# A change to a kernel

A Trainium2 kernel in raw Bass. Each change is traced through the code before it is run; then its result is given, and at the end why.

## The inputs

From the reference program:

~~~python
D_MODEL = 1024
BATCH = 1
SEQ = 256
DEPTH = 1
DEC_BATCH = 1
DEC_SEQ = 1024
PAST_LEN = 256
GRID_W = 64
D_ATT = 512
N_HEADS_ATT = 8
HEAD_DIM = 64
WIN_H = 8
WIN_W = 16
BAND_W = 2 * WIN_W
ATT_QBLOCK = 128
ATT_SCALE = HEAD_DIM ** -0.5
NEG_INF = -1e30
D_RG = 512
N_RG_BLOCKS = 8
RG_BLOCK = D_RG // N_RG_BLOCKS
CONV_W = 4
CONV_PAD_L = 2
CONV_PAD_R = 1
RG_C = 8.0
D_IN = 3 * D_ATT + 2 * D_RG
D_MIX = D_ATT + D_RG
N_KEYS = 128
N_EXPERTS = N_KEYS * N_KEYS
PEER_HEADS = 8
PEER_D_KEY = 256
PEER_D_HALF = PEER_D_KEY // 2
PEER_TOPK = 16
PEER_CHUNK = 128
RMS_EPS = 1e-6
kernel_name = "hybrid_natten_rglru_peer_diffusion_step"
_drawn_inputs = setup_inputs
def setup_inputs(seed: int = 0) -> dict:
    key = jax.random.key(seed)
    ks = jax.random.split(key, 26)
    nrm = lambda k, shape, s: jax.random.normal(k, shape, jnp.float32) * s
    lam_u = jax.random.uniform(ks[18], (DEPTH, 2, D_RG), jnp.float32, minval=0.9, maxval=0.999)
    return {
        "x_prompt": nrm(ks[0], (BATCH, SEQ, D_MODEL), 1.0),
        "x_sample": nrm(ks[1], (DEC_BATCH, DEC_SEQ, D_MODEL), 1.0),
        "c": nrm(ks[2], (DEC_BATCH, D_MODEL), 1.0),
        "cache_k": nrm(ks[3], (DEC_BATCH, DEPTH, PAST_LEN, N_HEADS_ATT, HEAD_DIM), 1.0),
        "cache_v": nrm(ks[4], (DEC_BATCH, DEPTH, PAST_LEN, N_HEADS_ATT, HEAD_DIM), 1.0),
        "state_rglru": nrm(ks[5], (DEC_BATCH, DEPTH, 2, D_RG), 0.5),
        "c_ctx": nrm(ks[6], (D_MODEL,), 1.0),
        "w_mod": nrm(ks[7], (DEPTH, D_MODEL, 6 * D_MODEL), 0.5 * D_MODEL ** -0.5),
        "b_mod": nrm(ks[8], (DEPTH, 6 * D_MODEL), 0.02),
        "norm_mix_w": 1.0 + nrm(ks[9], (DEPTH, D_MODEL), 0.02),
        "w_in": nrm(ks[10], (DEPTH, D_MODEL, D_IN), D_MODEL ** -0.5),
        "rpb": nrm(ks[11], (DEPTH, N_HEADS_ATT, 2 * WIN_H - 1, 2 * WIN_W - 1), 0.1),
        "conv_w": nrm(ks[12], (DEPTH, CONV_W, D_RG), CONV_W ** -0.5),
        "conv_b": nrm(ks[13], (DEPTH, D_RG), 0.02),
        "rg_w_a": nrm(ks[14], (DEPTH, 2, N_RG_BLOCKS, RG_BLOCK, RG_BLOCK), RG_BLOCK ** -0.5),
        "rg_b_a": nrm(ks[15], (DEPTH, 2, D_RG), 0.02),
        "rg_w_i": nrm(ks[16], (DEPTH, 2, N_RG_BLOCKS, RG_BLOCK, RG_BLOCK), RG_BLOCK ** -0.5),
        "rg_b_i": nrm(ks[17], (DEPTH, 2, D_RG), 0.02),
        "rg_lambda": jnp.log(lam_u) - jnp.log1p(-lam_u),
        "w_out": nrm(ks[19], (DEPTH, D_MIX, D_MODEL), D_MIX ** -0.5),
        "norm_ffn_w": 1.0 + nrm(ks[20], (DEPTH, D_MODEL), 0.02),
        "peer_w_q": nrm(ks[21], (DEPTH, D_MODEL, PEER_HEADS * PEER_D_KEY), D_MODEL ** -0.5),
        "peer_sub_keys": nrm(ks[22], (DEPTH, 2, N_KEYS, PEER_D_HALF), PEER_D_HALF ** -0.5),
        "peer_u": nrm(ks[23], (DEPTH, N_EXPERTS, D_MODEL), D_MODEL ** -0.5),
        "peer_v": nrm(ks[24], (DEPTH, N_EXPERTS, D_MODEL), 0.5),
        "norm_f_w": 1.0 + nrm(ks[25], (D_MODEL,), 0.02),
    }
def setup_inputs(seed=0):
    import zlib
    import numpy as np
    out = dict(_drawn_inputs(seed))
    spreads = {}
    factors = {'cache_k': 3.426,
     'cache_v': 2.861,
     'state_rglru': 6.07,
     'norm_mix_w': 2.859,
     'rpb': 8.0,
     'rg_b_a': 8.0,
     'rg_b_i': 6.837,
     'norm_ffn_w': 4.646,
     'norm_f_w': 2.803}
    for name, (base, spread) in spreads.items():
        noise = np.random.default_rng([zlib.crc32(name.encode()), seed]).standard_normal(out[name].shape)
        drawn = base * np.exp(spread * noise) if base else spread * noise
        out[name] = __import__('jax').numpy.asarray(drawn.astype(out[name].dtype))
    for name, factor in factors.items():
        out[name] = (out[name] * factor).astype(out[name].dtype)
    return out
~~~

## The kernel

This version passes the check below. Parts that the changes do not touch are left out, as marked.

~~~python
from contextlib import ExitStack
import numpy as np
import concourse.bass as bass
from concourse import mybir
FP32 = mybir.dt.float32
FP32R = mybir.dt.float32r
U32 = mybir.dt.uint32
I32 = mybir.dt.int32
ALU = mybir.AluOpType
ACT = mybir.ActivationFunctionType
AX = mybir.AxisListType.X
P = 128
D = 1024
KD = D // P
LATENT, CONTEXT = 1024, 256
T = LATENT + CONTEXT
TILES = T // P
LATENT_TILES = LATENT // P
DENSE_TILES, GATHER_TILES = 6, 4
CHUNKS = ((0, 512), (512, 512), (1024, 256))
SLAB = 512
HEADS, HD = 8, 64
GRID_W, WIN_H, WIN_W = 64, 8, 16
ROW_OFFSETS = 2 * WIN_H
# ... lines 25 to 28 left out
RG_TILES = 4
N_KEYS = 128
PEER_HEADS = 8
TOPK = 16
# ... lines 33 to 35 left out
class Chain:
    def __init__(self, engine, semaphore):
        self.engine, self.semaphore, self.n = engine, semaphore, 0
    def step(self, instruction):
        instruction.then_inc(self.semaphore, 1)
        self.n += 1
    def wait(self):
        self.engine.wait_ge(self.semaphore, self.n)
    def link(self, instruction):
        self.step(instruction)
        self.wait()
    def reset(self):
        self.engine.sem_clear(self.semaphore)
        self.n = 0
class Scope:
    def __init__(self, nc, stage):
        self.nc, self.stage, self.stack, self.semaphores = nc, stage, ExitStack(), []
    def __enter__(self):
        return self
    def __exit__(self, *error):
        return self.stack.__exit__(*error)
    def sb(self, name, shape, dtype=FP32):
        return self.stack.enter_context(self.nc.sbuf_tensor(f"{self.stage}_{name}", shape, dtype))
    def psum(self, name, shape):
        return self.stack.enter_context(self.nc.psum_tensor(f"{self.stage}_{name}", shape, FP32))
    def sem(self, name):
        semaphore = self.stack.enter_context(self.nc.semaphore(f"{self.stage}_{name}"))
        self.semaphores.append(semaphore)
        return semaphore
    def block(self, clear=False):
        if clear:
            self.stack.callback(self.clear_semaphores)
        return self.stack.enter_context(self.nc.Block())
    def clear_semaphores(self):
        for semaphore in self.semaphores:
            self.nc.sync.sem_clear(semaphore)
def constants_and_modulation(nc, io, keep, scratch):
    RING = 3
# ... lines 74 to 81 left out
        slab = s.sb("slab", [P, RING, KD, SLAB])
        gate = s.sb("gate", [P, 2, 2, D])
        col_ps = [s.psum(f"col_ps{n}", [P, SLAB]) for n in range(2)]
        gate_ps = [s.psum(f"gate_ps{n}", [P, SLAB]) for n in range(4)]
        small_in = s.sem("small_in")
        slab_in = [s.sem(f"slab_in{n}") for n in range(RING)]
# ... lines 88 to 94 left out
        own = s.sem("own_vector")
        own_pool = s.sem("own_pool")
        gate_out = s.sem("gate_out")
        block = s.block(clear=True)
# ... lines 99 to 115 left out
        def _(pool):
            c = Chain(pool, own_pool)
            c.link(nc.gpsimd.memset(keep["ident"][:, :], 0.0))
            c.link(nc.gpsimd.affine_select(out=keep["ident"][:, :], in_=keep["ident"][:, :],
                                           compare_op=ALU.not_equal, fill=1.0, base=0,
                                           pattern=[[-1, P]], channel_multiplier=1))
            c.link(nc.gpsimd.iota(keep["iota_int"][:, :], pattern=[[1, P]], base=0, channel_multiplier=0))
            c.link(nc.gpsimd.tensor_copy(keep["iota"][:, :], keep["iota_int"][:, :]))
        @block.scalar
        def _(act):
            act.wait_ge(small_in, 80)
            nc.scalar.activation(silu[:, :, :], cond[:, :, :], ACT.Silu).then_inc(silu_ready, 1)
# ... lines 128 to 179 left out
def input_norm(nc, io, keep, hT):
    with Scope(nc, "norm") as s:
# ... lines 182 to 187 left out
        ps = [s.psum(f"ps{n}", [P, KD, P]) for n in range(2)]
# ... lines 189 to 196 left out
        own = s.sem("own_vector")
        block = s.block()
# ... lines 199 to 203 left out
        def _(sp):
            def load(i, _):
                for j in range(2):
                    sp.wait_ge(xn_ready, 2 * i)
                    sp.dma_start(x[:, j, :], io["x"][2 * i + j]).then_inc(x_in[j], 16)
            pairs(sp, load)
        @block.scalar
        def _(act):
            act.wait_ge(eps_ready, 1)
            def body(i, _):
                c = Chain(act, own_act)
                for j in range(2):
                    act.wait_ge(x_in[j], 16 * i + 16)
                    c.link(nc.scalar.activation(square[:, j, :], x[:, j, :], ACT.Square, accum_out=total[:, j:j + 1]))
                    nc.scalar.activation(total[:, j:j + 1], total[:, j:j + 1], ACT.Sqrt, scale=1.0 / D,
                                         bias=eps[:, 0:1]).then_inc(root_ready, 1)
# ... lines 220 to 228 left out
        def _(pe):
            def body(i, _):
                for j in range(2):
                    pe.wait_ge(xn_ready, 2 * i + j + 1)
                    pe.wait_ge(placed, 2 * i)
                    for k in range(KD):
                        last = nc.tensor.transpose(ps[j][:, k, :], xn[:, j, k * P:(k + 1) * P], keep["ident"][:, :])
                    last.then_inc(turned, 1)
            pairs(pe, body)
        @block.vector
        def _(dve):
            nc.vector.memset(eps[:, :], EPS).then_inc(eps_ready, 1)
            def body(i, cnd):
                for j in range(2):
                    dve.wait_ge(root_ready, 2 * i + j + 1)
                    nc.vector.reciprocal(rstd[:, j:j + 1], total[:, j:j + 1]).then_inc(rstd_ready, 1)
                for j in range(2):
                    dve.wait_ge(turned, 2 * i + j + 1)
                    for k in range(KD):
                        last = nc.vector.tensor_scalar(
                            hT[:, k, bass.ts(2 * i + j, P)], ps[j][:, k, :], keep["factor"][:, 0, k, cnd:cnd + 1],
# ... lines 250 to 356 stand in the diff
        decays_ready = s.sem("decays_ready")
        ratio_ready = s.sem("ratio_ready")
        root_ready = s.sem("root_ready")
# ... lines 360 to 483 stand in the diff
        q_own = s.sb("q_own", [P, HEADS, P])
        score = s.sb("score", [P, 2, SPAN + PAST])
        prob = s.sb("prob", [P, 2, SPAN + PAST])
        probT = s.sb("probT", [P, 2, 7, P])
        low = s.sb("low", [P, HEADS])
        total = s.sb("total", [P, HEADS])
        share = s.sb("share", [P, HEADS])
# ... lines 491 to 511 left out
        own = s.sem("own_vector")
        block = s.block()
# ... lines 514 to 526 left out
        def _(sp):
            sp.dma_start(k_ctx[:, :, :], io["k_ctxT"]).then_inc(ctx_in, 16)
            sp.dma_start(v_ctx[:, :, :], io["v_ctx"].rearrange("l p n -> p l n")).then_inc(ctx_in, 16)
            sp.wait_ge(bias_ready, 1)
            for half in range(2):
                sp.dma_start(bias[half * 64:half * 64 + 64, :, half:half + 15, :], io["rel_bias"]).then_inc(bias_in, 16)
        @block.gpsimd
        def _(pool):
# ... lines 535 to 538 left out
            pool.sem_inc(bias_ready, 1)
            nc.gpsimd.memset(q_own[:, :, :], 0.0).then_inc(zeroed, 1)
            pool.wait_ge(bias_in, 32)
            rows = HEADS * ROW_OFFSETS
# ... lines 543 to 549 left out
            pool.sem_inc(bias_ready, 1)
            pool.wait_ge(s_taken, 4 * HEADS)
# ... lines 552 to 554 left out
            pool.sem_inc(bias_ready, 1)
        @block.tensor
        def _(pe):
            pe.wait_ge(ctx_in, 32)
            def body(n, b, key0, _, width, __):
                pe.wait_ge(q_ready, n + 1)
                keys = parts(width)
                def scores(h):
                    pe.wait_ge(s_taken, 8 * n + h - 1) if h >= 2 else pe.wait_ge(s_taken, 8 * n)
# ... lines 564 to 571 stand in the diff
                    pe.wait_ge(prob_ready, 8 * n + h + 1)
                    pe.wait_ge(probT_ready, 8 * n + h)
                    for i, (at, w) in enumerate(keys):
                        last = nc.tensor.transpose(t_ps[0:w, i * P:(i + 1) * P], prob[:, h % 2, at:at + w],
                                                   keep["ident"][:, :])
# ... lines 577 to 607 left out
        def _(act):
            def body(n, b, key0, _, width, __):
                full = width + PAST
                keys = parts(width)
                def exp(h):
# ... lines 613 to 615 left out
                    nc.scalar.activation(prob[:, h % 2, 0:full], score[:, h % 2, 0:full], ACT.Exp,
                                         bias=low[:, h:h + 1], accum_out=total[:, h:h + 1]).then_inc(prob_ready, 1)
# ... lines 618 to 636 left out
                nc.scalar.activation(catT[:, 0:4, bass.ds(b * P, P)], a_ps[:, :].rearrange("p (j q) -> p j q", q=P),
                                     ACT.Copy).then_inc(att_placed, 1)
            tiles(act, body)
        @block.vector
        def _(dve):
            dve.wait_ge(zeroed, 1)
            def body(n, b, key0, offset, width, generation):
                c = Chain(dve, own)
# ... lines 645 to 651 stand in the diff
                if width:
                    dve.wait_ge(bias_ready, 1 + generation)
                for h in range(HEADS):
                    dve.wait_ge(s_made, 8 * n + h + 1)
                    dve.wait_ge(prob_ready, 8 * n + h - 1) if h >= 2 else dve.wait_ge(prob_ready, 8 * n)
                    if width:
                        c.step(nc.vector.tensor_tensor(
# ... lines 659 to 663 left out
                    dve.sem_inc(s_taken, 1)
# ... lines 665 to 670 left out
                nc.vector.tensor_tensor(att[:, :].rearrange("p (h d) -> p h d", h=HEADS),
                                        o_ps[:, :].rearrange("p (h d) -> p h d", h=HEADS),
                                        share[:, :].unsqueeze(2).broadcast_to([P, HEADS, HD]),
                                        ALU.mult).then_inc(att_ready, 1)
# ... lines 675 to 678 left out
def out_projection(nc, io, keep, catT, scratch):
    with Scope(nc, "out") as s:
# ... lines 681 to 693 left out
        w_in = s.sem("w_in")
# ... lines 695 to 707 left out
        own = s.sem("own_vector")
        block = s.block()
# ... lines 710 to 751 left out
                        last = nc.tensor.transpose(t_ps[j][:, k, :], xn[:, j, k * P:(k + 1) * P], keep["ident"][:, :])
# ... lines 753 to 758 left out
            def copy(i):
                for j in range(2):
                    act.wait_ge(projected, 2 * i)
                    nc.scalar.activation(cat[:, j, :, :], catT[:, :, bass.ds((2 * i + j) * P, P)], ACT.Copy)\
                      .then_inc(cat_ready, 1)
# ... lines 764 to 806 left out
    SLABS = PEER_HEADS // 2
# ... lines 808 to 810 left out
        slab = s.sb("slab", [P, 2, KD, SLAB])
# ... lines 812 to 832 left out
        slab_in = [s.sem(f"slab_in{n}") for n in range(2)]
        slab_done = [s.sem(f"slab_done{n}") for n in range(2)]
# ... lines 835 to 845 left out
        e_ready = s.sem("e_ready")
# ... lines 847 to 851 left out
        own = s.sem("own_vector")
        block = s.block()
# ... lines 854 to 1071 left out
def place_weights(nc, io, keep, scratch, first, second, weight, tiles):
    BATCH, BATCHES = 4, 4
    STEP = BATCH * BATCHES
    with Scope(nc, "place") as s:
        mine = s.sb("mine", [P, 3, P])
        cols = s.sb("cols", [P, 3, P])
# ... lines 1078 to 1080 left out
        ps = [s.psum(f"ps{n}", [P, SLAB]) for n in range(BATCHES)]
# ... lines 1082 to 1085 left out
        made = s.sem("made")
        placed = s.sem("placed")
        stored = [s.sem(f"stored{n}") for n in range(2)]
        own = s.sem("own_vector")
        block = s.block()
# ... lines 1091 to 1126 left out
        def _(pool):
            def body(t, j, m, before):
                for b in range(BATCHES):
                    at = m * STEP + b * BATCH
                    pool.wait_ge(hot_ready, BATCHES * before + b + 1)
                    nc.gpsimd.tensor_tensor(
                        hot[:, b, 0, :, :], hot[:, b, 0, :, :],
                        cols[:, 2, bass.ds(at, BATCH)].unsqueeze(2).broadcast_to([P, BATCH, N_KEYS]),
                        ALU.mult).then_inc(left_ready, 1)
            walk(pool, None, body)
# ... lines 1137 to 1141 left out
                    last = nc.tensor.transpose(turn_ps[:, n * P:(n + 1) * P], mine[:, n, :], keep["ident"][:, :])
# ... lines 1143 to 1153 left out
        def _(act):
            def start(t, j, i):
                act.wait_ge(stored[j], 16 * i)
            def body(t, j, m, before):
                for b in range(BATCHES):
                    act.wait_ge(made, BATCHES * before + b + 1 + BATCHES)
                    nc.scalar.activation(grid[j][:, :, bass.ds(m * STEP + b * BATCH, BATCH)],
                                         ps[b][:, :].rearrange("p (t n) -> p n t", t=BATCH), ACT.Copy)\
                      .then_inc(placed, 1)
            walk(act, start, body)
        @block.sync
        def _(sp):
            g = scratch["g"].rearrange("b a t -> a b t")
            with sp.Fori(0, tiles // 2) as i:
                for j in range(2):
                    sp.wait_ge(placed, (2 * i + j + 1) * per_tile + BATCHES)
                    sp.dma_start(g[:, :, bass.ds((2 * i + j) * P, P)], grid[j][:, :, :]).then_inc(stored[j], 16)
            for j in range(2):
                sp.wait_ge(stored[j], 16 * (tiles // 2))
def experts(nc, io, scratch, expert_id, share):
    ROUNDS, PAIR = N_KEYS // 2, 2
    TOK = DENSE_TILES * P
    HALF = TOK // 2
    BATCH, RING = 8, 4
    PER_TILE = SLOTS // BATCH
    with Scope(nc, "exp") as s:
        xT = [s.sb(f"xT_{n}", [P, KD, TOK], FP32R) for n in ("hi", "lo")]
        u = [s.sb(f"u_{n}", [P, 2, KD, P], FP32R) for n in ("hi", "lo")]
        v = [s.sb(f"v_{n}", [P, 2, PAIR, D], FP32R) for n in ("hi", "lo")]
        w = [s.sb(f"w_{n}", [P, 2, PAIR, TOK], FP32R) for n in ("hi", "lo")]
        acc = s.sb("acc", [P, DENSE_TILES, D])
# ... lines 1185 to 1195 left out
        gelu = s.sb("gelu", [P, 2, BATCH])
# ... lines 1197 to 1223 left out
        gelu_ready = s.sem("gelu_ready")
# ... lines 1225 to 1228 left out
        block = s.block()
# ... lines 1230 to 1403 left out
        def _(dve):
# ... lines 1405 to 1417 left out
            def body(r, parity, tile):
# ... lines 1419 to 1466 left out
                D, X = dot_product, add_row
# ... lines 1468 to 1482 left out
def final_norm(nc, io, scratch):
    with Scope(nc, "last") as s:
# ... lines 1485 to 1493 left out
        w_in = s.sem("w_in")
# ... lines 1495 to 1501 left out
        own = s.sem("own_vector")
        block = s.block()
# ... lines 1504 to 1508 left out
        def _(sp):
            sp.dma_start(norm_w[:, :], io["norm_f"].partition_broadcast(P)).then_inc(w_in, 16)
            sp.dma_start(gate[:, :, :], scratch["gate"][1]).then_inc(w_in, 16)
# ... lines 1512 to 1521 left out
            for j in range(2):
                sp.wait_ge(y_out[j], 16 * TILES // 2)
        @block.scalar
        def _(act):
            act.wait_ge(x2_ready, 1)
            def body(i, _):
                c = Chain(act, own_act)
                for j in range(2):
                    act.wait_ge(x2_ready, 2 * i + j + 2)
                    c.link(nc.scalar.activation(square[:, :], f[:, j, :], ACT.Square, accum_out=total[:, j:j + 1]))
                    nc.scalar.activation(total[:, j:j + 1], total[:, j:j + 1], ACT.Sqrt, scale=1.0 / D,
                                         bias=eps[:, 0:1]).then_inc(root_ready, 1)
                c.reset()
            pairs(act, body)
        @block.vector
        def _(dve):
            nc.vector.memset(eps[:, :], EPS).then_inc(x2_ready, 1)
            dve.wait_ge(w_in, 32)
            def body(i, cnd):
                c = Chain(dve, own)
                for j in range(2):
# ... lines 1543 to 1545 left out
                    nc.vector.tensor_tensor(f[:, j, :], f[:, j, :], x1[:, j, :], ALU.add).then_inc(x2_ready, 1)
                for j in range(2):
# ... lines 1548 to 1550 left out
                    nc.vector.scalar_tensor_tensor(y[:, j, :], f[:, j, :], rstd[:, j:j + 1], norm_w[:, :],
                                                   ALU.mult, ALU.mult).then_inc(y_ready, 1)
                c.reset()
            pairs(dve, body)
def program(nc, io, stop=99):
    scratch = {name: nc.dram_tensor(f"scratch_{name}", shape, FP32).ap() for name, shape in SCRATCH.items()}
    with Scope(nc, "keep") as s:
        keep = {
            "ident": s.sb("ident", [P, P]),
# ... lines 1560 to 1563 left out
        }
        constants_and_modulation(nc, io, keep, scratch)
        if stop <= 1: return
# ... lines 1567 to 1579 stand in the diff
            out_projection(nc, io, keep, catT, scratch)
            if stop <= 6: return
        with Scope(nc, "peer") as r:
            expert_id = r.sb("expert_id", [P, GATHER_TILES * SLOTS], I32)
            share = r.sb("share", [P, GATHER_TILES * SLOTS])
            with Scope(nc, "routes") as q:
                first = q.sb("first", [P, TILES * PEER_HEADS // 2, 2 * TOPK])
# ... lines 1587 to 1599 left out
    arrays, io = laid_out(inputs), {}
    for name, a in arrays.items():
        io[name] = nc.dram_tensor(f"in_{name}", a.shape, mybir.dt.from_np(a.dtype), kind="ExternalInput").ap()
    for name, shape in OUTPUTS.items():
        io[name] = nc.dram_tensor(f"out_{name}", shape, FP32, kind="ExternalOutput").ap()
# ... lines 1605 to 1611 left out
def laid_out(inputs):
    a = {k: np.asarray(x) for k, x in inputs.items()}
    def columns(rows):
        rows = np.atleast_2d(rows)
        return np.ascontiguousarray(rows.reshape(rows.shape[0], -1, P).transpose(2, 0, 1))
    w_in = a["w_in"][0].reshape(D, 5, 512)
    blocks = np.zeros((RG_TILES, P, 4, P), np.float32)
    for n, w in enumerate((a["rg_w_a"][0, 0], a["rg_w_i"][0, 0], a["rg_w_a"][0, 1], a["rg_w_i"][0, 1])):
        for b in range(8):
            at = 64 * (b % 2)
# ... lines 1622 to 1625 left out
    toeplitz = rpb[:, :, k_col - q_col + GRID_W - 1]
    out = {
        "x": np.concatenate([a["x_sample"][0], a["x_prompt"][0]]).reshape(TILES, P, D),
        "cond": np.ascontiguousarray(columns(np.stack([a["c"][0], a["c_ctx"]])).transpose(0, 2, 1)),
        "w_mod": a["w_mod"][0],
        "b_mod": a["b_mod"][0],
# ... lines 1632 to 1638 stand in the diff
        "rg_blocks": blocks,
        "rg_cols": columns(np.concatenate([a["conv_w"][0], a["conv_b"], a["rg_b_a"][0], a["rg_b_i"][0],
                                           a["rg_lambda"][0], a["state_rglru"][0, 0]])),
        "w_out": a["w_out"][0],
        "w_q": a["peer_w_q"][0],
        "keysT": np.ascontiguousarray(a["peer_sub_keys"][0].transpose(2, 0, 1)),
# ... lines 1645 to 1650 left out
~~~

## The check

Each version is built for the chip and then run in the instruction-level simulator with its race detector on. The run must end, and the outputs must be finite and agree with the reference within bounds. A version can fail by a data race, a semaphore race, a deadlock, NaN or inf, wrong values, a read of memory that it has not written, or a refusal by the build. The simulator fills memory that was never written with NaN and refuses most reads of bytes that still belong to an earlier tile.

## Change 1, to the kernel above

~~~diff
--- before.py
+++ after.py
@@ -250,107 +250,45 @@
                             keep["mod_cols"][:, 0, k, cnd:cnd + 1], ALU.mult, ALU.add)
                     last.then_inc(placed, 1)
             pairs(dve, body)
-def input_projection(nc, io, hT, fused, v):
+RG = dict(conv=0, conv_bias=4, bias_a=5, bias_i=7, lam=9, state=11, decay=13, decay_neg=15)
+RG_ROWS, RG_ALL = 13, 17
+X0, Y0, Q0, K0 = 1, 5, 9, 13
+def projection_and_rg_lru(nc, io, keep, hT, fused, v):
     w_in = io["w_in"].rearrange("(j p) n -> p j n", p=P)
+    segments = ((0, LATENT), (LATENT, CONTEXT))
+    HALF = SLAB // 2
+    SLABS, SLOTS_PER_SLAB = 4, 8
+    PRODUCTS = 4 * len(CHUNKS)
+    V_UNITS = 2 * TILES
     with Scope(nc, "proj") as s:
-        slab = s.sb("slab", [P, 2, KD, SLAB])
+        slab = [s.sb(f"slab{n}", [P, KD, HALF]) for n in range(2)]
         k_out = s.sb("k_out", [P, 2, SLAB])
-        ps = [s.psum(f"ps{n}", [P, SLAB]) for n in range(6)]
-        slab_in = [s.sem(f"slab_in{n}") for n in range(2)]
-        slab_done = [s.sem(f"slab_done{n}") for n in range(2)]
-        made = s.sem("made")
-        taken = [s.sem("taken_act"), s.sem("taken_dve")]
-        v_made = s.sem("v_made")
-        v_taken = s.sem("v_taken")
-        stored = s.sem("stored")
-        block = s.block()
-        VK = TILES + 2
-        @block.sync
-        def _(sp):
-            with sp.Fori(0, 2) as a:
-                for n in range(2):
-                    sp.wait_ge(slab_done[n], a)
-                    sp.dma_start(slab[:, n, :, :], w_in[:, :, bass.ts(2 * a + n, SLAB)]).then_inc(slab_in[n], 16)
-            for n in range(2):
-                sp.wait_ge(slab_done[n], 2)
-                at = (4, 1)[n] * SLAB
-                sp.dma_start(slab[:, n, :, :], w_in[:, :, at:at + SLAB]).then_inc(slab_in[n], 16)
-            sp.wait_ge(v_taken, VK)
-            for t in range(2):
-                sp.dma_start(io["new_v"][t * P:(t + 1) * P, :], v[:, LATENT_TILES + t, :]).then_inc(stored, 16)
-                sp.dma_start(io["new_k"][t * P:(t + 1) * P, :], k_out[:, t, :]).then_inc(stored, 16)
-            sp.wait_ge(stored, 64)
-        @block.tensor
-        def _(pe):
-            with pe.Fori(0, 2) as a:
-                for n in range(2):
-                    pe.wait_ge(slab_in[n], 16 * a + 16)
-                    for ct in range(4):
-                        turn = 4 * n + ct
-                        pe.wait_ge(taken[turn % 2], 4 * a + turn // 2)
-                        for k in range(KD):
-                            for c, (at, width) in enumerate(CHUNKS):
-                                last = nc.tensor.matmul(ps[3 * (turn % 2) + c][:, 0:width],
-                                                        slab[:, n, k, ct * P:(ct + 1) * P],
-                                                        hT[:, k, at:at + width], start=(k == 0), stop=(k == KD - 1))
-                        last.then_inc(made, 1)
-                    pe.wait_ge(made, 8 * a + 4 * n + 4)
-                    pe.sem_inc(slab_done[n], 1)
-            pe.wait_ge(taken[0], 8)
-            pe.wait_ge(taken[1], 8)
-            for i in range(VK):
-                t = i if i < TILES else i - 2
-                if i == 0 or i == TILES:
-                    pe.wait_ge(slab_in[i // TILES], 48)
-                if i >= 4:
-                    pe.wait_ge(v_taken, i - 3)
-                for k in range(KD):
-                    last = nc.tensor.matmul(ps[i % 4][:, :], hT[:, k, t * P:(t + 1) * P], slab[:, i // TILES, k, :],
-                                            start=(k == 0), stop=(k == KD - 1))
-                last.then_inc(v_made, 1)
-        @block.scalar
-        def _(act):
-            with act.Fori(0, 2) as a:
-                for turn in range(0, 8, 2):
-                    act.wait_ge(made, 8 * a + turn + 1)
-                    for c, (at, width) in enumerate(CHUNKS):
-                        last = nc.scalar.activation(fused[:, 8 * a + turn, at:at + width], ps[c][:, 0:width], ACT.Copy)
-                    last.then_inc(taken[0], 1)
-        @block.vector
-        def _(dve):
-            with dve.Fori(0, 2) as a:
-                for turn in range(1, 8, 2):
-                    dve.wait_ge(made, 8 * a + turn + 1)
-                    for c, (at, width) in enumerate(CHUNKS):
-                        last = nc.vector.tensor_copy(fused[:, 8 * a + turn, at:at + width], ps[3 + c][:, 0:width])
-                    last.then_inc(taken[1], 1)
-            for i in range(VK):
-                dve.wait_ge(v_made, i + 1)
-                out = v[:, i, :] if i < TILES else k_out[:, i - TILES, :]
-                nc.vector.tensor_copy(out, ps[i % 4][:, :]).then_inc(v_taken, 1)
-RG_COLUMNS = dict(conv=0, conv_bias=4, bias_a=5, bias_i=7, decay=9, state=11)
-def rg_lru(nc, io, fused, catT):
-    segments = ((0, LATENT), (LATENT, CONTEXT))
-    with Scope(nc, "rg") as s:
-        cols = s.sb("cols", [P, 13, RG_TILES])
-        now = s.sb("now", [P, 13])
-        decay = s.sb("decay", [P, 2])
-        decay_neg = s.sb("decay_neg", [P, 2])
-        work = s.sb("work", [P, 4, 2])
+        cols = s.sb("cols", [P, RG_ALL, RG_TILES])
+        taps = s.sb("taps", [P, 5])
+        now = s.sb("now", [P, RG_ALL])
+        work = s.sb("work", [P, 4, 2, RG_TILES])
         weights = s.sb("weights", [P, 4, P])
         states = s.sb("states", [P, 2, RG_TILES])
-        xc = s.sb("xc", [P, T])
         r = s.sb("r", [P, T])
         i_gate = s.sb("i_gate", [P, T])
         a_t = s.sb("a_t", [P, T])
         q_t = s.sb("q_t", [P, T])
         h = [s.sb("h_fwd", [P, T]), s.sb("h_bwd", [P, T])]
-        gelu = s.sb("gelu", [P, T])
-        ps = [s.psum(f"ps{n}", [P, 3 * SLAB]) for n in range(2)]
+        ps = [s.psum(f"ps{n}", [P, SLAB]) for n in range(6)]
+        gate_ps = [s.psum(f"gate_ps{n}", [P, SLAB]) for n in range(2)]
+        slab_in = [s.sem(f"slab_in{n}") for n in range(2)]
+        made = s.sem("made")
+        taken = s.sem("taken")
+        v_made = s.sem("v_made")
+        v_taken = s.sem("v_taken")
+        k_turned = s.sem("k_turned")
+        k_taken = s.sem("k_taken")
+        stored = s.sem("stored")
         cols_in = s.sem("cols_in")
         weights_in = s.sem("weights_in")
         e_ready = s.sem("e_ready")
         decay_asked = s.sem("decay_asked")
+        now_ready = s.sem("now_ready")
         conv_ready = s.sem("conv_ready")
         product = s.sem("product")
         gates_ready = s.sem("gates_ready")
@@ -360,124 +298,235 @@
         scanned = s.sem("scanned")
         gelu_ready = s.sem("gelu_ready")
         tile_done = s.sem("tile_done")
-        stored = s.sem("stored")
         own_act = s.sem("own_act")
         own = s.sem("own_vector")
         block = s.block()
+        def v_units(slot):
+            return [u for u in range(V_UNITS) if u * SLOTS_PER_SLAB // V_UNITS == slot]
         @block.sync
         def _(sp):
-            sp.dma_start(cols[:, :, :], io["rg_cols"]).then_inc(cols_in, 16)
-            with sp.Fori(0, RG_TILES) as ct:
-                sp.wait_ge(product, 4 * ct)
+            def load_half(a, n):
+                sp.dma_start(slab[n][:, :, :], w_in[:, :, bass.ds(a * SLAB + n * HALF, HALF)]).then_inc(slab_in[n], 16)
+            def load_weights(ct):
                 sp.dma_start(weights[:, :, :], io["rg_blocks"][ct]).then_inc(weights_in, 16)
+            sp.dma_start(cols[:, 0:RG_ROWS, :], io["rg_cols"]).then_inc(cols_in, 16)
+            load_half(0, 0)
+            load_half(0, 1)
+            load_weights(0)
+            sp.wait_ge(made, 2)
+            load_half(1, 0)
+            sp.wait_ge(made, 4)
+            load_half(1, 1)
+            with sp.Fori(1, SLABS) as a:
+                sp.wait_ge(made, 4 * a + 2)
+                load_half(a + 1, 0)
+                sp.wait_ge(product, PRODUCTS * a)
+                load_weights(a)
+                sp.wait_ge(made, 4 * a + 4)
+                load_half(a + 1, 1)
+            sp.wait_ge(v_taken, V_UNITS)
+            sp.wait_ge(k_taken, 2)
+            for t in range(2):
+                sp.dma_start(io["new_v"][t * P:(t + 1) * P, :], v[:, LATENT_TILES + t, :]).then_inc(stored, 16)
+                sp.dma_start(io["new_k"][t * P:(t + 1) * P, :], k_out[:, t, :]).then_inc(stored, 16)
             sp.wait_ge(tile_done, RG_TILES)
             sp.dma_start(io["new_state"], states[:, :, :]).then_inc(stored, 16)
-            sp.wait_ge(stored, 16)
+            sp.wait_ge(stored, 80)
         @block.tensor
         def _(pe):
-            with pe.Fori(0, RG_TILES) as ct:
-                pe.wait_ge(weights_in, 16 * ct + 16)
-                pe.wait_ge(conv_ready, ct + 1)
-                for n in range(4):
-                    if n >= 2:
-                        pe.wait_ge(gates_ready, 4 * ct + n - 1)
+            def gate_products(ct, slot):
+                if slot == 0:
+                    pe.wait_ge(weights_in, 16 * ct + 16)
+                    pe.wait_ge(conv_ready, ct + 1)
+                for g in (2 * slot, 2 * slot + 1):
+                    if g < PRODUCTS:
+                        at, width = CHUNKS[g % 3]
+                        pe.wait_ge(gates_ready, PRODUCTS * ct + g + 1)
+                        nc.tensor.matmul(gate_ps[g % 2][:, 0:width], weights[:, g // 3, :],
+                                         fused[:, ct, at:at + width], start=True, stop=True).then_inc(product, 1)
+            def features(a, slot):
+                ct, half = slot // 2, slot % 2
+                if half == 0:
+                    if ct % 2 == 0:
+                        pe.wait_ge(slab_in[ct // 2], 16 * a + 16)
+                    pe.wait_ge(taken, 4 * a + ct + 1)
+                for k in range(half * KD // 2, (half + 1) * KD // 2):
+                    for c, (at, width) in enumerate(CHUNKS):
+                        last = nc.tensor.matmul(ps[3 * (ct % 2) + c][:, 0:width],
+                                                slab[ct // 2][:, k, ct % 2 * P:(ct % 2 + 1) * P],
+                                                hT[:, k, at:at + width], start=(k == 0), stop=(k == KD - 1))
+                if half == 1:
+                    last.then_inc(made, 1)
+            for slot in range(SLOTS_PER_SLAB):
+                features(0, slot)
+            with pe.Fori(1, SLABS) as a:
+                for slot in range(SLOTS_PER_SLAB):
+                    gate_products(a - 1, slot)
+                    features(a, slot)
+            for slot in range(SLOTS_PER_SLAB):
+                gate_products(RG_TILES - 1, slot)
+                for u in v_units(slot):
+                    t, half = u % TILES, u // TILES
+                    if t == 0:
+                        pe.wait_ge(slab_in[half], 16 * (SLABS + 1))
+                    if u < 6:
+                        pe.wait_ge(taken, 4 * SLABS + 2)
                     else:
-                        pe.wait_ge(gates_ready, 4 * ct)
-                    for at, width in CHUNKS:
-                        last = nc.tensor.matmul(ps[n % 2][:, at:at + width], weights[:, n, :], xc[:, at:at + width],
-                                                start=True, stop=True)
-                    last.then_inc(product, 1)
+                        pe.wait_ge(v_taken, u - 5)
+                    for k in range(KD):
+                        last = nc.tensor.matmul(ps[u % 6][:, 0:HALF], hT[:, k, t * P:(t + 1) * P], slab[half][:, k, :],
+                                                start=(k == 0), stop=(k == KD - 1))
+                    last.then_inc(v_made, 1)
+            pe.wait_ge(v_taken, V_UNITS)
+            for t in range(2):
+                for j in range(4):
+                    last = nc.tensor.transpose(ps[t][:, j * P:(j + 1) * P],
+                                               fused[:, K0 + j, LATENT + t * P:LATENT + (t + 1) * P],
+                                               keep["ident"][:, :])
+                last.then_inc(k_turned, 1)
         @block.scalar
         def _(act):
-            with act.Fori(0, RG_TILES) as ct:
+            act.sem_inc(taken, 2)
+            act.sem_inc(gates_ready, 2)
+            def copy_features(a, slot):
+                if slot % 2:
+                    ct = slot // 2
+                    act.wait_ge(made, 4 * a + ct + 1)
+                    for c, (at, width) in enumerate(CHUNKS):
+                        last = nc.scalar.activation(fused[:, X0 + 4 * a + ct, at:at + width],
+                                                    ps[3 * (ct % 2) + c][:, 0:width], ACT.Copy)
+                    last.then_inc(taken, 1)
+            def copy_v(_, slot):
+                for u in v_units(slot):
+                    t, half = u % TILES, u // TILES
+                    act.wait_ge(v_made, u + 1)
+                    nc.scalar.activation(v[:, t, half * HALF:(half + 1) * HALF], ps[u % 6][:, 0:HALF], ACT.Copy)\
+                      .then_inc(v_taken, 1)
+            def tile(ct, copy):
                 c = Chain(act, own_act)
-                act.wait_ge(decay_asked, ct + 1)
-                nc.scalar.activation(work[:, 1, :], work[:, 0, :], ACT.Exp, scale=-1.0).then_inc(e_ready, 1)
-                act.wait_ge(tile_done, ct)
-                nc.scalar.activation(gelu[:, :], fused[:, 12 + ct, :], ACT.Gelu_apprx_tanh).then_inc(gelu_ready, 1)
-                for d in range(2):
-                    if d == 1:
-                        act.wait_ge(scanned, 2 * ct + 1)
-                    act.wait_ge(product, 4 * ct + 2 * d + 1)
-                    c.link(nc.scalar.activation(r[:, :], ps[0][:, 0:T], ACT.Sigmoid,
-                                                bias=now[:, RG_COLUMNS["bias_a"] + d:RG_COLUMNS["bias_a"] + d + 1]))
-                    act.sem_inc(gates_ready, 1)
-                    act.wait_ge(product, 4 * ct + 2 * d + 2)
-                    nc.scalar.activation(i_gate[:, :], ps[1][:, 0:T], ACT.Sigmoid,
-                                         bias=now[:, RG_COLUMNS["bias_i"] + d:RG_COLUMNS["bias_i"] + d + 1])\
-                      .then_inc(gates_ready, 1)
-                    nc.scalar.activation(a_t[:, :], r[:, :], ACT.Exp, scale=decay[:, d:d + 1])
-                    nc.scalar.activation(q_t[:, :], r[:, :], ACT.Tanh, scale=decay_neg[:, d:d + 1])\
+                act.wait_ge(now_ready, ct + 1)
+                def sigmoids(slot):
+                    for g in (2 * slot, 2 * slot + 1):
+                        n, (at, width) = g // 3, CHUNKS[g % 3]
+                        d, out, row = n // 2, (r, i_gate)[n % 2], (RG["bias_a"], RG["bias_i"])[n % 2] + n // 2
+                        if g == 6:
+                            act.wait_ge(ratio_ready, 2 * ct + 1)
+                        if g == 9:
+                            act.wait_ge(scanned, 2 * ct + 1)
+                        act.wait_ge(product, PRODUCTS * ct + g + 1)
+                        c.link(nc.scalar.activation(out[:, at:at + width], gate_ps[g % 2][:, 0:width], ACT.Sigmoid,
+                                                    bias=now[:, row:row + 1]))
+                        act.sem_inc(gates_ready, 1)
+                def decays(d):
+                    decay, decay_neg = RG["decay"] + d, RG["decay_neg"] + d
+                    nc.scalar.activation(a_t[:, :], r[:, :], ACT.Exp, scale=now[:, decay:decay + 1])
+                    nc.scalar.activation(q_t[:, :], r[:, :], ACT.Tanh, scale=now[:, decay_neg:decay_neg + 1])\
                       .then_inc(decays_ready, 1)
+                def root(d):
                     act.wait_ge(ratio_ready, 2 * ct + d + 1)
                     nc.scalar.activation(q_t[:, :], q_t[:, :], ACT.Sqrt, scale=2.0).then_inc(root_ready, 1)
+                a = ct + 1
+                sigmoids(0); copy(a, 0)
+                sigmoids(1); copy(a, 1)
+                sigmoids(2); decays(0); copy(a, 2)
+                root(0); sigmoids(3); copy(a, 3)
+                sigmoids(4); copy(a, 4)
+                sigmoids(5); decays(1); copy(a, 5)
+                root(1); copy(a, 6)
+                copy(a, 7)
+                act.wait_ge(taken, 4 + ct + 1 + 2)
+                nc.scalar.activation(fused[:, Y0 + ct, :], fused[:, Y0 + ct, :], ACT.Gelu_apprx_tanh)\
+                  .then_inc(gelu_ready, 1)
                 c.reset()
+            act.wait_ge(decay_asked, 1)
+            nc.scalar.activation(work[:, 1, :, :], work[:, 0, :, :], ACT.Exp, scale=-1.0).then_inc(e_ready, 1)
+            for slot in range(SLOTS_PER_SLAB):
+                copy_features(0, slot)
+            with act.Fori(0, RG_TILES - 1) as ct:
+                tile(ct, copy_features)
+            tile(RG_TILES - 1, copy_v)
         @block.vector
         def _(dve):
             dve.wait_ge(cols_in, 16)
-            with dve.Fori(0, RG_TILES) as ct:
-                c = Chain(dve, own)
-                dve.wait_ge(product, 4 * ct)
-                c.link(nc.vector.tensor_copy(now[:, :], cols[:, :, ct]))
-                col = lambda n: now[:, n:n + 1]
-                lam = now[:, 9:11]
-                c.link(nc.vector.tensor_scalar_mul(work[:, 2, :], lam, -1.0))
-                c.link(nc.vector.tensor_tensor(work[:, 0, :], lam, work[:, 2, :], ALU.max))
-                dve.sem_inc(decay_asked, 1)
-                dve.wait_ge(e_ready, ct + 1)
-                z, z2, tmp, acc = work[:, 0, :], work[:, 2, :], work[:, 3, :], work[:, 1, :]
-                c.link(nc.vector.tensor_scalar_add(tmp, acc, 2.0))
-                c.link(nc.vector.reciprocal(tmp, tmp))
-                c.link(nc.vector.tensor_tensor(z, acc, tmp, ALU.mult))
-                c.link(nc.vector.tensor_tensor(z2, z, z, ALU.mult))
-                c.link(nc.vector.tensor_scalar(acc, z2, 1.0 / 17, 1.0 / 15, ALU.mult, ALU.add))
-                for odd in range(13, 0, -2):
-                    c.link(nc.vector.tensor_tensor(acc, acc, z2, ALU.mult))
-                    c.link(nc.vector.tensor_scalar_add(acc, acc, 1.0 / odd))
-                c.link(nc.vector.tensor_tensor(acc, acc, z, ALU.mult))
-                c.link(nc.vector.tensor_scalar(tmp, lam, 0.0, 8.0, ALU.min, ALU.mult))
-                c.link(nc.vector.tensor_scalar_mul(acc, acc, 16.0))
-                c.link(nc.vector.tensor_tensor(decay[:, :], tmp, acc, ALU.subtract))
-                c.link(nc.vector.tensor_tensor(decay_neg[:, :], acc, tmp, ALU.subtract))
-                x = fused[:, 8 + ct, :]
-                c.link(nc.vector.tensor_scalar(xc[:, :], x, col(2), col(4), ALU.mult, ALU.add))
+            c = Chain(dve, own)
+            lam = cols[:, RG["lam"]:RG["lam"] + 2, :]
+            z, acc, z2, tmp = [work[:, n, :, :] for n in range(4)]
+            c.link(nc.vector.tensor_scalar_mul(z2, lam, -1.0))
+            c.link(nc.vector.tensor_tensor(z, lam, z2, ALU.max))
+            dve.sem_inc(decay_asked, 1)
+            dve.wait_ge(e_ready, 1)
+            c.link(nc.vector.tensor_scalar_add(tmp, acc, 2.0))
+            c.link(nc.vector.reciprocal(tmp, tmp))
+            c.link(nc.vector.tensor_tensor(z, acc, tmp, ALU.mult))
+            c.link(nc.vector.tensor_tensor(z2, z, z, ALU.mult))
+            c.link(nc.vector.tensor_scalar(acc, z2, 1.0 / 17, 1.0 / 15, ALU.mult, ALU.add))
+            for odd in range(13, 0, -2):
+                c.link(nc.vector.tensor_tensor(acc, acc, z2, ALU.mult))
+                c.link(nc.vector.tensor_scalar_add(acc, acc, 1.0 / odd))
+            c.link(nc.vector.tensor_tensor(acc, acc, z, ALU.mult))
+            c.link(nc.vector.tensor_scalar(tmp, lam, 0.0, 8.0, ALU.min, ALU.mult))
+            c.link(nc.vector.tensor_scalar_mul(acc, acc, 16.0))
+            c.link(nc.vector.tensor_tensor(cols[:, RG["decay"]:RG["decay"] + 2, :], tmp, acc, ALU.subtract))
+            c.link(nc.vector.tensor_tensor(cols[:, RG["decay_neg"]:RG["decay_neg"] + 2, :], acc, tmp, ALU.subtract))
+            def convolve(c, ct):
+                c.link(nc.vector.tensor_copy(taps[:, :], cols[:, 0:5, ct]))
+                tap_col = lambda n: taps[:, n:n + 1]
+                c.link(nc.vector.tensor_scalar(fused[:, ct, :], fused[:, X0 + ct, :], tap_col(2), tap_col(4),
+                                               ALU.mult, ALU.add))
                 for tap, shift in ((0, -2), (1, -1), (3, 1)):
                     for at, width in segments:
                         lo, hi = at + max(0, -shift), at + width - max(0, shift)
                         c.step(nc.vector.scalar_tensor_tensor(
-                            xc[:, lo:hi], fused[:, 8 + ct, lo + shift:hi + shift], col(tap), xc[:, lo:hi],
-                            ALU.mult, ALU.add))
+                            fused[:, ct, lo:hi], fused[:, X0 + ct, lo + shift:hi + shift], tap_col(tap),
+                            fused[:, ct, lo:hi], ALU.mult, ALU.add))
                     c.wait()
                 dve.sem_inc(conv_ready, 1)
+            dve.wait_ge(taken, 1 + 2)
+            convolve(c, 0)
+            c.reset()
+            def tile(ct, is_last):
+                c = Chain(dve, own)
+                c.link(nc.vector.tensor_copy(now[:, :], cols[:, :, ct]))
+                dve.sem_inc(now_ready, 1)
                 for d in range(2):
-                    dve.wait_ge(gates_ready, 4 * ct + 2 * d + 2)
-                    c.step(nc.vector.tensor_tensor(i_gate[:, :], i_gate[:, :], xc[:, :], ALU.mult))
+                    dve.wait_ge(gates_ready, PRODUCTS * ct + 6 * d + 6 + 2)
+                    c.step(nc.vector.tensor_tensor(i_gate[:, :], i_gate[:, :], fused[:, ct, :], ALU.mult))
                     dve.wait_ge(decays_ready, 2 * ct + d + 1)
                     c.link(nc.vector.tensor_scalar_add(r[:, :], q_t[:, :], 1.0))
                     c.link(nc.vector.reciprocal(r[:, :], r[:, :]))
                     nc.vector.tensor_tensor(q_t[:, :], q_t[:, :], r[:, :], ALU.mult).then_inc(ratio_ready, 1)
                     dve.wait_ge(root_ready, 2 * ct + d + 1)
                     c.link(nc.vector.tensor_tensor(i_gate[:, :], i_gate[:, :], q_t[:, :], ALU.mult))
-                    for (at, width), first in zip(segments, (col(11 + d), 0.0)):
+                    for (at, width), first in zip(segments, (now[:, RG["state"] + d:RG["state"] + d + 1], 0.0)):
                         cut = slice(at, at + width) if d == 0 else \
                             slice(at + width - 1, at - 1 if at else None, -1)
                         c.step(nc.vector.tensor_tensor_scan(h[d][:, cut], a_t[:, cut], i_gate[:, cut], first,
                                                             ALU.mult, ALU.add))
                     c.wait()
                     dve.sem_inc(scanned, 1)
+                    if d == 0 and not is_last:
+                        convolve(c, ct + 1)
                 edge = (T - 1, LATENT)
                 for d in range(2):
                     c.step(nc.vector.tensor_copy(states[:, d, bass.ds(ct, 1)], h[d][:, edge[d]:edge[d] + 1]))
                 c.wait()
                 c.link(nc.vector.tensor_tensor(h[0][:, :], h[0][:, :], h[1][:, :], ALU.add))
                 dve.wait_ge(gelu_ready, ct + 1)
-                c.link(nc.vector.tensor_tensor(catT[:, 4 + ct, :], h[0][:, :], gelu[:, :], ALU.mult))
+                c.link(nc.vector.tensor_tensor(fused[:, Y0 + ct, :], h[0][:, :], fused[:, Y0 + ct, :], ALU.mult))
                 dve.sem_inc(tile_done, 1)
                 c.reset()
+            with dve.Fori(0, RG_TILES - 1) as ct:
+                tile(ct, False)
+            tile(RG_TILES - 1, True)
+            for t in range(2):
+                dve.wait_ge(k_turned, t + 1)
+                nc.vector.tensor_copy(k_out[:, t, :], ps[t][:, :]).then_inc(k_taken, 1)
+            dve.wait_ge(v_made, V_UNITS)
+            nc.vector.tensor_copy(hT[:, 4:8, :], fused[:, Y0:Y0 + 4, :])
 def attention(nc, io, keep, fused, v, catT):
     SPAN = 9 * GRID_W
     with Scope(nc, "att") as s:
-        bias = fused[:, 8:16, :].rearrange("p a t -> p (a t)")[:, 0:HEADS * ROW_OFFSETS * GRID_W]\
+        bias = fused[:, 0:8, :].rearrange("p a t -> p (a t)")[:, 0:HEADS * ROW_OFFSETS * GRID_W]\
             .rearrange("p (h j c) -> p h j c", h=HEADS, j=ROW_OFFSETS)
         k_ctx = s.sb("k_ctx", [P, 4, PAST])
         v_ctx = s.sb("v_ctx", [P, 2, 512])
@@ -564,8 +613,8 @@
                     for at in range(0, width, SLAB):
                         w = min(SLAB, width - at)
                         nc.tensor.matmul(s_ps[h % 2][:, at:at + w], q_own[:, h, :],
-                                         fused[:, 4 + h // 2, bass.ds(key0 + at, w)], start=True, stop=True)
-                    rhs = k_ctx[:, h // 2, :] if width else fused[:, 4 + h // 2, LATENT:T]
+                                         fused[:, K0 + h // 2, bass.ds(key0 + at, w)], start=True, stop=True)
+                    rhs = k_ctx[:, h // 2, :] if width else fused[:, K0 + h // 2, LATENT:T]
                     nc.tensor.matmul(s_ps[h % 2][:, width:width + PAST], q_own[:, h, :], rhs,
                                      start=True, stop=True).then_inc(s_made, 1)
                 def turn(h):
@@ -645,7 +694,7 @@
                 dve.wait_ge(s_made, 8 * n)
                 for half in range(2):
                     rows = slice(64 * half, 64 * half + 64)
-                    c.step(nc.vector.tensor_scalar_mul(q_own[rows, half::2, :], fused[rows, 0:4, bass.ds(b * P, P)],
+                    c.step(nc.vector.tensor_scalar_mul(q_own[rows, half::2, :], fused[rows, Q0:Q0 + 4, bass.ds(b * P, P)],
                                                        ATT_SCALE))
                 c.wait()
                 dve.sem_inc(q_ready, 1)
@@ -1567,13 +1616,11 @@
         with Scope(nc, "mix") as m:
             catT = m.sb("catT", [P, KD, T])
             with Scope(nc, "heads") as h:
-                fused = h.sb("fused", [P, 16, T])
+                fused = h.sb("fused", [P, K0 + 4, T])
                 v = h.sb("v", [P, TILES, SLAB])
                 input_norm(nc, io, keep, catT)
                 if stop <= 2: return
-                input_projection(nc, io, catT, fused, v)
-                if stop <= 3: return
-                rg_lru(nc, io, fused, catT)
+                projection_and_rg_lru(nc, io, keep, catT, fused, v)
                 if stop <= 4: return
                 attention(nc, io, keep, fused, v, catT)
             if stop <= 5: return
@@ -1632,7 +1679,7 @@
         "b_mod_cols": columns(a["b_mod"][0].reshape(6, D)),
         "norm_cols": columns(np.stack([a["norm_mix_w"][0], a["norm_ffn_w"][0]])),
         "norm_f": a["norm_f_w"],
-        "w_in": np.ascontiguousarray(w_in[:, [0, 1, 3, 4, 2]].reshape(D, -1)),
+        "w_in": np.ascontiguousarray(w_in[:, [3, 4, 0, 1, 2]].reshape(D, -1)),
         "rel_bias": np.ascontiguousarray(toeplitz.transpose(2, 0, 1, 3)),
         "k_ctxT": np.ascontiguousarray(a["cache_k"][0, 0].reshape(PAST, 4, P).transpose(2, 1, 0)),
         "v_ctx": a["cache_v"][0, 0].reshape(2, P, 512),
~~~

### Trace

1. Hunks in order.
 - `projection_and_rg_lru` replaces two functions. The slab becomes two half tensors, there are six `ps` and two `gate_ps` banks, the conv output goes into `fused[:, ct]`, and semaphores are new or renamed.
 - The engine bodies now interleave gate products, feature matmuls, v units, copies and the recurrence. K is turned by transposes, and Y is copied into `hT[:, 4:8]`.
 - Attention: bias lives in `fused` 0:8, keys at `K0`, queries at `Q0`.
 - `program`: `fused` has 17 slots. `laid_out`: column blocks are ordered [3,4,0,1,2].

2. Layout. The old order put q, k, x, y in slots 0, 4, 8, 12, so blocks 3 and 4 are x and y. Now slab a lands at `X0 + 4 * a + ct`: x 1..4, y 5..8, q 9..12, k 13..16. Slab 4 is v, columns 2048..2559. The edited attention offsets match. The bias needs 8*16*64 = 8192 elements, which is 6.4 slots of 1280, clear of q at 9.

3. Space. catT 40960, fused 87040, v 20480, slabs 16384, k_out 4096, six rows of T 30720, weights 2048, small ones about 520: about 202250 bytes. The usable space is about 208 KiB, about 212,800. That leaves about 10.6 KB for `keep`, whose visible members (ident, iota, iota_int, factor, mod_cols) are near 2 KB; some lines are left out. PSUM is 6 + 2 = 8 banks, exactly full.

4. Slab loads. `load_half(1, 0)` follows made 2, and `load_half(1, 1)` follows made 4. Trip a=1 uses made 6 and 8, and a=3 uses 14 and 16, loading slab 4. PE adds 4 per slab, 16 in all, and made 4a+2 means both ct of half 0 are finished. Each `slab_in` reaches 80 = 16*(SLABS+1), which v awaits. Could two loads on one semaphore overlap? Each later load needs matmuls that waited for the earlier one, so no.

5. Weights. Load a waits `product` 12a. Tile ct's 12 products are issued in slots 0..5 of PE trip ct+1, so load 1 follows the last read of weights 0. Does SP stall PE here? Half 0 of slab a+1 is already issued before that wait, and PE trip a finishes without it.

6. Bank turnover. `taken` and `gates_ready` start at 2 through ACT's `sem_inc`. Feature index f = 4a+ct waits f+1, so f-1 copies, which covers f-2, the previous user of its three banks. Product g waits 12ct+g+1, so g-1 sigmoids in that tile, covering g-2 in the same `gate_ps`. First trip: 1 and 2 pass at once; g=2 needs sigmoid 0. The trio of banks stays open across two slots, but gate products use other banks, so no `start` clears a partial sum; the Trainium skill's PSUM page limits that clearing to the bank written.

7. Deadlock, middle trip a=2, ct=1. PE slot 0 needs weights 32 and conv_ready 2; DVE makes that convolution in tile 0 after d=0. ACT `sigmoids(0)`, then `sigmoids(1)`, then copy slot 1 needs made 9, reachable after products 2 and 3. `root(0)` needs ratio_ready, which needs six sigmoids and `decays(0)`, both earlier on ACT. g=9 needs `scanned`, which needs root(0), earlier still. PE slot 4 needs seven or eight sigmoids, given by `sigmoids(3)`. Nothing circles.

8. v units. Slots hold u = 0-2, 3-4, 5-7, 8-9, 10-12, 13-14, 15-17, 18-19. u below 6 waits taken 18, which is all 16 copies. u=6 in slot 2 needs v_taken 1, copied in ACT slot 0; u=12 in slot 4 needs 7, copied in slot 2; u=17 in slot 6 needs 12, copied in slot 4. ACT never awaits a unit from a later slot, so this drains. Halves write `v` columns 0:256 and 256:512.

9. Aliasing in `fused`. Convolution ct+1 writes slot ct+1, the old x of tile ct, and reads slot ct+2. Does PE or DVE still use slot ct+1 as x? Only convolution ct read it, already waited by its chain. Tile ct's products and the d=1 multiply read slot ct, untouched. Reads of x 1..3: the ACT copies of slab 0 precede tile 0's decays in the queue, and DVE has awaited `decays_ready` 1. Convolution 0 waits taken 3, one copy. The queue is FIFO on ScalarE, as the skill's PSUM page states.

10. Shared work buffers. r: DVE writes it as scratch for d=0 and raises ratio_ready, which g=6 awaits. i_gate and a_t for d=1 follow `scanned` 2ct+1, since decays(1) comes after g=9. For the next tile's d=0, ACT awaits now_ready ct+1, which DVE raises after finishing the previous tile. `now` itself is overwritten after DVE saw decays_ready 2ct+2, whose Tanh is ACT's last reader. q_t passes by ratio_ready and root_ready.

11. Coefficients. `cols` rows 0:13 come by DMA; rows 13..16 are written with `c.link` before `now` copies all 17. Old decay was tmp - acc and still is. `work` roles 0,1,2,3 for z, acc, z2, tmp match the old ones. g//3 = 0..3 picks a0, i0, a1, i1, with rows 5, 7, 6, 8: right biases.

12. Own chains and resets. The DVE prelude resets after convolve's wait; each tile resets after a final link. ACT resets after twelve waited sigmoids. No pending increment crosses a clear. gelu in place waits taken 7+ct, so ct+5 copies, including y of that tile. `stored` totals 5*16 = 80, waited only once.

13. K output. PE waits v_taken 20 before reusing `ps[0]` and `ps[1]`, last used by u=18 and 19. K features 13..16 are complete since taken 18. Token columns start at 1024, and the result is token by feature, as `new_k` needs. DVE copies out, then SP awaits k_taken 2 before its DMA.

14. The alias `hT` = catT. `hT[:, 4:8, :]` is overwritten while PE might read it; `dve.wait_ge(v_made, V_UNITS)` precedes, and transposes read only `fused`. The copied Y is chain-waited. The copy raises no semaphore, and later bias writes hit slots 5 and 6 of `fused`. The block's end has to order that. `input_norm` likewise leaves its last placement with no printed waiter inside its own block before the next stage reads hT, so the passing design rests on the block's exit ordering all engines.

15. Operand rules: conv taps are fp32 [P,1] scalars, matmul widths are at most 512, and transposes are fp32 into one bank. Loops starting at 1 and indices such as a-1 stay in range (0..2, top column 2560).

16. Weighing: no fault is found. The riskiest access is the late overwrite of `hT[:, 4:8]`, closed by the wait on `v_made` 20. Remaining doubt lies in builder behaviour and the unsignalled last copy. The forecast is a pass.

Verdict before the run: it passes the check (chance of passing: 83 in 100).

### Result

The version passed the check.

## Why change 1 passed

A near version deadlocked:

~~~text
DeadlockException: Deadlock detected!
simulate(): machine quiescent with 7 timeline(s) still parked — deadlock:
  The program has branches, so an instruction said to be still to come may never run.
  Core 0: ACT is stuck at I-1729 (Activation, kernel.py:442): proj_taken (Sem129) is 18 and must be >= 22. Everything found on this core that adds to it has run; ACT I-1608 (Activation, kernel.py:396) is the last in program order.
[cut]
~~~

From that version to this one:

~~~diff
--- before.py
+++ after.py
@@ -414,8 +414,4 @@
                         if g == 9:
                             act.wait_ge(scanned, 2 * ct + 1)
-                        if g == 0 and not isinstance(ct, int):
-                            act.wait_ge(scanned, 2 * ct)
-                        if g == 0 and isinstance(ct, int) and ct > 0:
-                            act.wait_ge(scanned, 2 * ct)
                         act.wait_ge(product, PRODUCTS * ct + g + 1)
                         c.link(nc.scalar.activation(out[:, at:at + width], gate_ps[g % 2][:, 0:width], ACT.Sigmoid,
@@ -439,5 +435,5 @@
                 root(1); copy(a, 6)
                 copy(a, 7)
-                act.wait_ge(taken, 4 * (ct + 2) + 2)
+                act.wait_ge(taken, 4 + ct + 1 + 2)
                 nc.scalar.activation(fused[:, Y0 + ct, :], fused[:, Y0 + ct, :], ACT.Gelu_apprx_tanh)\
                   .then_inc(gelu_ready, 1)
~~~

The place most easily broken is ACT's last trip, `tile(RG_TILES - 1, copy_v)`. It runs the same code as the looped trips, but its copies raise `v_taken`, not `taken`. So `taken` ends at 2 + 16 = 18.

The near version waited `4 * (ct + 2) + 2`, which is 10, 14 and 18 for ct 0 to 2, each reached by that tile's own slab copies. At ct = 3 it asks for 22. The message says exactly this: ACT parked with `proj_taken` 18 "and must be >= 22", and everything that adds to it has run.

The passing line `act.wait_ge(taken, 4 + ct + 1 + 2)` asks for 7 + ct, at most 10. That counts the two initial credits and ct + 5 copies, which is through `fused[:, Y0 + ct, :]`, the only data the Gelu needs.

The rule comes from the code and the message: a wait may not exceed the sum of all increments to its semaphore.

The other hunk dropped waits on `scanned` that `act.wait_ge(now_ready, ct + 1)` already implies, since DVE raises `now_ready` after finishing the preceding tile. They have no part in the deadlock.

On a chip. No chip run of this version is shown, and a pass in the simulator leaves that open.

The trace in hindsight. The forecast was right. Step 12 decided it: "gelu in place waits taken 7+ct, so ct+5 copies, including y of that tile". Step 8 supplies the ceiling, "taken 18, which is all 16 copies"; at ct = 3 the wait is 10, though the trace does not write that trip out. Recounted, space (202248 bytes), v slots, bank credits and `stored` 80 agree. Step 3's `keep` members and step 14's block exit rested on left-out lines or builder behaviour. The pass settles the space and, for the simulator only, the unsignalled copy into `hT`."}

To carry over. When a loop's last trip is peeled with a different callback, recount for that trip every wait on a semaphore the callback no longer raises, against the total of all its increments, initial credits included.
